# A change to a kernel

A Trainium2 kernel in raw Bass for eight cores. Each change is traced through the code before it is run; then its result is given, and at the end why.

## The reference

~~~python
import jax, jax.numpy as jnp
from jax import lax
import numpy as np
D_MODEL = 2048
BATCH = 8
SEQ = 2048
DEPTH = 2
GRID_W = 64
CTX_LEN = 256
N_MIXERS = 2
N_SUB = 3
D_FF = 5632
MACARON = 0.5
LRU_WIDTH = D_MODEL
LRU_HEADS = 16
LRU_BLOCK = LRU_WIDTH // LRU_HEADS
CONV_W = 4
RG_C = 8.0
N_FGROUPS = 8
FGROUP = D_MODEL // N_FGROUPS
N_REC = (DEPTH + 1) // 2
N_FOU = DEPTH // 2
EPS = 1e-6
kernel_name = 'hybrid_rglru_fnet_macaron_dit'
def rmsnorm(x, g):
    xf = x.astype(jnp.float32)
    y = xf * lax.rsqrt(jnp.mean(xf * xf, axis=-1, keepdims=True) + EPS)
    return (y * g.astype(jnp.float32)).astype(x.dtype)
def modulate(h, shift, scale):
    return h * (1 + scale) + shift
def adaln(cvec, w, b):
    m = (jax.nn.silu(cvec) @ w + b)[:, None, :]
    return jnp.split(m, 3 * N_SUB, axis=-1)
def swiglu(h, w_in, w_out):
    gate, up = jnp.split(h @ w_in, 2, axis=-1)
    return (jax.nn.silu(gate) * up) @ w_out
def ffn_sublayer(x, g_pre, g_post, shift, scale, gate, w_in, w_out):
    y = swiglu(modulate(rmsnorm(x, g_pre), shift, scale), w_in, w_out)
    return x + MACARON * gate * rmsnorm(y, g_post)
def centred_dwconv(v, w, b, axis):
    n = v.shape[axis]
    left = CONV_W // 2
    pad = [(0, 0)] * v.ndim
    pad[axis] = (left, CONV_W - 1 - left)
    vp = jnp.pad(v, pad)
    out = b
    for k in range(CONV_W):
        out = out + w[k] * lax.slice_in_dim(vp, k, k + n, axis=axis)
    return out
def block_diag(v, w, b):
    bsz, n, r = v.shape
    y = jnp.einsum('blhi,hij->blhj', v.reshape(bsz, n, LRU_HEADS, LRU_BLOCK), w)
    return y.reshape(bsz, n, r) + b
def rglru_coeffs(v, wa, ba, wx, bx, lam):
    r = jax.nn.sigmoid(block_diag(v, wa, ba)).astype(jnp.float32)
    i = jax.nn.sigmoid(block_diag(v, wx, bx)).astype(jnp.float32)
    log_a = -RG_C * r * jax.nn.softplus(-lam.astype(jnp.float32))
    a = jnp.exp(log_a)
    mult = jnp.sqrt(-jnp.expm1(2.0 * log_a))
    return a, mult * i * v.astype(jnp.float32)
def linear_scan(a, b, h0, reverse):
    def comb(lhs, rhs):
        a1, b1 = lhs
        a2, b2 = rhs
        return a1 * a2, a2 * b1 + b2
    a_cum, b_cum = lax.associative_scan(comb, (a, b), axis=1, reverse=reverse)
    return a_cum * h0[:, None, :] + b_cum
def rglru_mixer(h_lat, h_ctx, rows, w_in, conv_w, conv_b, gate_w, gate_b, lam, w_out, need_ctx_out):
    bsz, n, _ = h_lat.shape
    g_lat, v_lat = jnp.split(h_lat @ w_in, 2, axis=-1)
    v_lat = centred_dwconv(v_lat.reshape(bsz, rows, GRID_W, LRU_WIDTH), conv_w, conv_b, axis=2)
    v_lat = v_lat.reshape(bsz, n, LRU_WIDTH)
    v_ctx = centred_dwconv(h_ctx @ w_in[:, LRU_WIDTH:], conv_w, conv_b, axis=1)
    zeros = jnp.zeros((bsz, LRU_WIDTH), jnp.float32)
    y_lat = jnp.zeros((bsz, n, LRU_WIDTH), jnp.float32)
    y_ctx = jnp.zeros(v_ctx.shape, jnp.float32)
    for d, reverse in enumerate((False, True)):
        a_c, b_c = rglru_coeffs(v_ctx, gate_w[d, 0], gate_b[d, 0], gate_w[d, 1], gate_b[d, 1], lam[d])
        h_c = linear_scan(a_c, b_c, zeros, reverse)
        h_end = h_c[:, 0] if reverse else h_c[:, -1]
        a_l, b_l = rglru_coeffs(v_lat, gate_w[d, 0], gate_b[d, 0], gate_w[d, 1], gate_b[d, 1], lam[d])
        y_lat = y_lat + linear_scan(a_l, b_l, h_end, reverse)
        if need_ctx_out:
            y_ctx = y_ctx + h_c
    out_lat = (jax.nn.gelu(g_lat) * y_lat.astype(h_lat.dtype)) @ w_out
    out_ctx = None
    if need_ctx_out:
        g_ctx = h_ctx @ w_in[:, :LRU_WIDTH]
        out_ctx = (jax.nn.gelu(g_ctx) * y_ctx.astype(h_ctx.dtype)) @ w_out
    return out_lat, out_ctx
def fourier_mixer(h, w_out):
    bsz, n, _ = h.shape
    hg = h.reshape(bsz, n, N_FGROUPS, FGROUP).astype(jnp.float32)
    f = jnp.fft.fftn(hg, axes=(1, 3), norm='ortho').real
    return f.reshape(bsz, n, D_MODEL).astype(h.dtype) @ w_out
def setup_inputs(seed: int = 0) -> dict:
    key = jax.random.key(seed)
    ks = jax.random.split(key, 20)
    f32 = jnp.float32
    x = jax.random.normal(ks[0], (BATCH, SEQ, D_MODEL), f32)
    c = jax.random.normal(ks[1], (BATCH, D_MODEL), f32)
    ctx = jax.random.normal(ks[2], (BATCH, CTX_LEN, D_MODEL), f32)
    c_ctx = jax.random.normal(ks[3], (D_MODEL,), f32)
    mod_w = jax.random.normal(ks[4], (DEPTH, D_MODEL, 3 * N_SUB * D_MODEL), f32) * (0.5 * D_MODEL ** -0.5)
    mod_b = jax.random.normal(ks[5], (DEPTH, 3 * N_SUB * D_MODEL), f32) * 0.01
    norm_g = 1.0 + 0.01 * jax.random.normal(ks[6], (DEPTH, 2 * N_SUB, D_MODEL), f32)
    ffn_w_in = jax.random.normal(ks[7], (DEPTH, 2, D_MODEL, 2 * D_FF), f32) * D_MODEL ** -0.5
    ffn_w_out = jax.random.normal(ks[8], (DEPTH, 2, D_FF, D_MODEL), f32) * D_FF ** -0.5
    rec_w_in = jax.random.normal(ks[9], (N_REC, D_MODEL, 2 * LRU_WIDTH), f32) * D_MODEL ** -0.5
    rec_conv_w = jax.random.normal(ks[10], (N_REC, CONV_W, LRU_WIDTH), f32) * CONV_W ** -0.5
    rec_conv_b = jax.random.normal(ks[11], (N_REC, LRU_WIDTH), f32) * 0.01
    rec_gate_w = jax.random.normal(ks[12], (N_REC, 2, 2, LRU_HEADS, LRU_BLOCK, LRU_BLOCK), f32) * LRU_BLOCK ** -0.5
    rec_gate_b = jax.random.normal(ks[13], (N_REC, 2, 2, LRU_WIDTH), f32) * 0.01
    a_target = jax.random.uniform(ks[14], (N_REC, 2, LRU_WIDTH), f32, minval=0.9, maxval=0.999)
    s = a_target ** (1.0 / RG_C)
    rec_lam = jnp.log(s) - jnp.log1p(-s)
    rec_w_out = jax.random.normal(ks[15], (N_REC, LRU_WIDTH, D_MODEL), f32) * LRU_WIDTH ** -0.5
    fou_w_out = jax.random.normal(ks[16], (N_FOU, D_MODEL, D_MODEL), f32) * D_MODEL ** -0.5
    return {'x': x, 'c': c, 'ctx': ctx, 'c_ctx': c_ctx, 'mod_w': mod_w, 'mod_b': mod_b,
            'norm_g': norm_g, 'ffn_w_in': ffn_w_in, 'ffn_w_out': ffn_w_out,
            'rec_w_in': rec_w_in, 'rec_conv_w': rec_conv_w, 'rec_conv_b': rec_conv_b,
            'rec_gate_w': rec_gate_w, 'rec_gate_b': rec_gate_b, 'rec_lam': rec_lam,
            'rec_w_out': rec_w_out, 'fou_w_out': fou_w_out}
def reference(x, c, ctx, c_ctx, mod_w, mod_b, norm_g, ffn_w_in, ffn_w_out, rec_w_in, rec_conv_w,
              rec_conv_b, rec_gate_w, rec_gate_b, rec_lam, rec_w_out, fou_w_out):
    rows = x.shape[1] // GRID_W
    last_rec = ((DEPTH - 1) // N_MIXERS) * N_MIXERS
    for i in range(DEPTH):
        is_rec = (i % N_MIXERS) == 0
        j = i // N_MIXERS
        ctx_used = i <= last_rec
        ctx_full = i < last_rec
        g = norm_g[i]
        sh1, sc1, gt1, sh2, sc2, gt2, sh3, sc3, gt3 = adaln(c, mod_w[i], mod_b[i])
        x = ffn_sublayer(x, g[0], g[1], sh1, sc1, gt1, ffn_w_in[i, 0], ffn_w_out[i, 0])
        hc = None
        if ctx_used:
            m_ctx = adaln(c_ctx[None], mod_w[i], mod_b[i])
            ctx = ffn_sublayer(ctx, g[0], g[1], m_ctx[0], m_ctx[1], m_ctx[2], ffn_w_in[i, 0], ffn_w_out[i, 0])
            hc = modulate(rmsnorm(ctx, g[2]), m_ctx[3], m_ctx[4])
        hx = modulate(rmsnorm(x, g[2]), sh2, sc2)
        if is_rec:
            y, yc = rglru_mixer(hx, hc, rows, rec_w_in[j], rec_conv_w[j], rec_conv_b[j], rec_gate_w[j],
                                rec_gate_b[j], rec_lam[j], rec_w_out[j], ctx_full)
        else:
            y = fourier_mixer(hx, fou_w_out[j])
            yc = fourier_mixer(hc, fou_w_out[j]) if ctx_full else None
        x = x + gt2 * rmsnorm(y, g[3])
        x = ffn_sublayer(x, g[4], g[5], sh3, sc3, gt3, ffn_w_in[i, 1], ffn_w_out[i, 1])
        if ctx_full:
            ctx = ctx + m_ctx[5] * rmsnorm(yc, g[3])
            ctx = ffn_sublayer(ctx, g[4], g[5], m_ctx[6], m_ctx[7], m_ctx[8], ffn_w_in[i, 1], ffn_w_out[i, 1])
    return x
~~~

## The kernel

This version passes the check below. Parts that the changes do not touch are left out, as marked.

~~~python
import math
from contextlib import ExitStack
import numpy as np
import ml_dtypes
import concourse.bass as bass
import concourse.mybir as mybir
from concourse.bass_utils import run_bass_kernel_spmd
F32 = mybir.dt.float32
BF16 = mybir.dt.bfloat16
AF = mybir.ActivationFunctionType
ALU = mybir.AluOpType
D = 2048
KC = 16
SEQ = 2048
TT = 512
NT = 4
CTX = 256
DFF = 5632
JC = 44
EPS = 1e-6
# ... lines 21 to 27 stand in the diff
        self.name = name
        self.w = None
        self.r = []
class Sched:
    def __init__(self, nc):
        self.nc = nc
        self.es = ExitStack()
        self.eng = {"pe": nc.tensor, "act": nc.scalar, "dve": nc.vector,
                    "pool": nc.gpsimd, "sp": nc.sync}
# ... lines 37 to 41 left out
        self.sb_off = SB_BASE
        self.sb_top = SB_LIMIT
# ... lines 44 to 49 left out
    def sbuf(self, name, shape, dtype):
        esz = 2 if dtype == BF16 else 4
        nbytes = int(np.prod(shape[1:])) * esz
        nbytes = (nbytes + 63) // 64 * 64
        self.uid += 1
        t = self.nc.alloc_sbuf_tensor_at(f"{name}_{self.uid}", list(shape), dtype, offset=self.sb_off)
        self.sb_off += nbytes
        assert self.sb_off <= self.sb_top, (name, self.sb_off, self.sb_top)
        return t
    def alias(self, name, shape, dtype, offset):
        self.uid += 1
        return self.nc.alloc_sbuf_tensor_at(f"{name}_{self.uid}", list(shape), dtype, offset=offset)
# ... lines 62 to 77 left out
        self.sb_off = m
# ... lines 79 to 101 left out
    def op(self, stream, fn, reads=(), writes=()):
        self._deps(stream, reads, writes)
        ins = fn(self.eng[stream])
        key = "E_" + stream
        self.cnt[key] += 1
        ins.then_inc(self.sems[key], 1)
        ev = (key, self.cnt[key])
        self._commit(ev, reads, writes)
        return ev
    def dma(self, stream, dsem, fn, reads=(), writes=()):
        self._deps(stream, reads, writes)
        key = "D_" + dsem
        sem = self._sem(key)
        inss = fn(self.eng[stream])
        if not isinstance(inss, (list, tuple)):
            inss = [inss]
        for ins in inss:
            ins.then_inc(sem, 16)
            self.cnt[key] += 16
        ev = (key, self.cnt[key])
        self._commit(ev, reads, writes)
        return ev
# ... lines 124 to 135 left out
class Ring:
    def __init__(self, S, name, n, shape, dtype):
        self.name = name
        self.n = n
        self.bufs, self.offs = [], []
        for i in range(n):
            self.offs.append(S.sb_off)
            self.bufs.append(S.sbuf(f"{name}{i}", shape, dtype))
        self.res = [Res(f"{name}{i}") for i in range(n)]
        self.i = 0
    def next(self):
        k = self.i % self.n
        self.i += 1
        return self.bufs[k], self.res[k], f"{self.name}{k}"
def mm_group(e, out, pairs):
    n = len(pairs)
    ins = None
    for i, (l, r) in enumerate(pairs):
        ins = e.matmul(out, l, r, start=(i == 0), stop=(i == n - 1))
    return ins
def build(nsub=6):
# ... lines 157 to 174 left out
    xs = nc.dram_tensor("xs", [KC, 128, SEQ], F32, kind="Internal").ap()
# ... lines 176 to 180 left out
    wpm = nc.dram_tensor("wpm", [KC, 128, 8, 2, 128], BF16, kind="Internal").ap()
    rsd = nc.dram_tensor("rsd", [NT + 1, 128, TT], F32, kind="Internal").ap()
    ysd = nc.dram_tensor("ysd", [KC, 128, TT], F32, kind="Internal").ap()
    S = Sched(nc)
    PA = S.es.enter_context(nc.psum_tensor("PA", [128, 2048], F32))
    PB = S.es.enter_context(nc.psum_tensor("PB", [128, 2048], F32))
    rPA = [Res(f"pa{i}") for i in range(4)]
    rPB = [Res(f"pb{i}") for i in range(4)]
    bank = lambda P, b, n=512: P[:, b * 512:b * 512 + n]
    def dres(name, ntile):
        return [[Res(f"{name}{t}_{m}") for m in range(KC)] for t in range(ntile)]
    r_xT, r_xs, r_out = dres("xT", NT), dres("xs", NT), dres("out", NT)
    r_ctxT, r_ctxs = dres("ctxT", 1), dres("ctxs", 1)
    r_zs = [Res(f"zs{c}") for c in range(KC)]
    r_rsd = [Res(f"rsd{t}") for t in range(NT + 1)]
    vecs = S.sbuf("vecs", [128, NV], F32)
# ... lines 197 to 202 stand in the diff
    coef = S.sbuf("coef", [128, 64], F32)
    r_vecs, r_mods, r_der, r_const, r_scb, r_coef = Res(), [Res(), Res()], Res(), Res(), Res(), Res()
# ... lines 205 to 210 stand in the diff
        return vecs[:, base + idx:base + idx + 1]
    def modcol(l, q, kc, which):
        i = (q * 16 + kc) * 2 + which
        return mods[l][:, i:i + 1]
    def modvec(l, q, which):
        t = mods[l]
        a = t[:, 0:1]
        return bass.AP(a.tensor, a.offset + q * 32 + which, [list(a.ap[0]), [2, 16]])
    def dercol(l, s, which, kind, kc):
        i = ((l * 3 + s) * 2 + which) * 32 + kind * 16 + kc
        return der[:, i:i + 1]
    def adaln_evac(l, a, b):
        n = b - a
        for which in range(2):
            def ev(e, which=which):
                t = mods[l][:, 0:1]
                o = bass.AP(t.tensor, t.offset + 2 * a + which, [list(t.ap[0]), [2, n]])
                p = PB[:, 1536:1537]
                pi = bass.AP(p.tensor, p.offset + 2 * a + which, [list(p.ap[0]), [2, n]])
                return e.tensor_tensor(out=o, in0=pi, in1=vecs[:, V_MODB + l * 144 + a:V_MODB + l * 144 + b],
                                       op=ALU.add)
            S.op("dve", ev, reads=[r_modps, r_vecs], writes=[r_mods[l]])
    def der_scale(l, s):
        q0 = 3 * s
        for which in range(2):
            def da(e, which=which):
                i0 = ((l * 3 + s) * 2 + which) * 32
                return e.scalar_tensor_tensor(
                    out=der[:, i0:i0 + 16], in0=modvec(l, q0 + 1, which), scalar=1.0,
                    in1=vecs[:, V_NG + (l * 6 + 2 * s) * 16:V_NG + (l * 6 + 2 * s) * 16 + 16],
                    op0=ALU.add, op1=ALU.mult)
            S.op("dve", da, reads=[r_mods[l], r_vecs], writes=[r_der])
    def der_gate(l, s):
        q0 = 3 * s
        gc = 0.5 if s != 1 else 1.0
        for which in range(2):
            def dg(e, which=which):
                i0 = ((l * 3 + s) * 2 + which) * 32 + 16
                return e.scalar_tensor_tensor(
                    out=der[:, i0:i0 + 16], in0=modvec(l, q0 + 2, which), scalar=gc,
# ... lines 251 to 258 left out
    def alloc_common(W, n_xinA=3):
        W.xy = S.sbuf("xy", [128, KC, TT], F32)
        W.r_xy = [Res(f"xy{m}") for m in range(KC)]
        W.rs = S.sbuf("rs", [128, TT], F32)
        W.r_rs = Res("rs")
        W.rsq = S.sbuf("rsq", [128, TT], F32)
        W.r_rsq = Res("rsq")
# ... lines 266 to 272 stand in the diff
        W.r_hb = [[Res(f"hb{h}_{k}") for k in range(KC)] for h in range(2)]
        W.pre_alt = 0
        if n_xinA > 3:
            W.rs2 = S.sbuf("rs2", [128, TT], F32)
            W.r_rs2 = Res("rs2")
    M_BASE = S.mark()
    WC = Work()
    alloc_common(WC)
    def start(jobs):
# ... lines 282 to 284 left out
        W = WC
        xb1 = S.sbuf("xb1", [128, KC, TT], F32)
        r_xb1 = [Res(f"xb1{m}") for m in range(KC)]
        wm = Ring(S, "wm", 8, [128, 16 * 128], BF16)
        X = [(W.xy, W.r_xy, W.rs, W.r_rs), (xb1, r_xb1, W.rsq, W.r_rsq)]
        seq = [q * 16 + kc for kc in range(KC) for q in range(2)]
        wq = []
        def load(i):
            if i < len(seq):
                buf, rb, dn = wm.next()
                S.dma("pool", dn, lambda e: e.dma_start(out=buf[:], in_=modw[0, seq[i]], max_dma_last_dim=8192), writes=[rb])
                wq.append((buf, rb))
        for i in range(8):
            load(i)
        for p in range(4):
            for h in range(2):
                xt, rx = X[h][0], X[h][1]
                src, r_src, t0, ti = jobs[h][0], jobs[h][1], jobs[h][4], jobs[h][6]
# ... lines 303 to 305 left out
        for kc in range(KC):
            for h in range(2):
                xt, rx = X[h][0], X[h][1]
# ... lines 309 to 312 left out
        def mod_mm(kc):
            for q in range(2):
                buf, rb = wq.pop(0)
                P, b, rpm = pmb[kc % 6]
# ... lines 317 to 321 left out
        def mod_ev(kc):
            for q in range(2):
                idx = q * 16 + kc
                P, b, rpm = pmb[kc % 6]
# ... lines 326 to 330 left out
            for which in range(2):
                i0 = which * 32 + kc
                S.op("dve", lambda e, i0=i0, kc=kc, which=which: e.tensor_scalar(
                    out=der[:, i0:i0 + 1], in0=mods[0][:, (16 + kc) * 2 + which:(16 + kc) * 2 + which + 1],
                    scalar1=1.0, scalar2=vecs[:, V_NG + kc:V_NG + kc + 1], op0=ALU.add, op1=ALU.mult),
# ... lines 336 to 338 left out
        for h in range(2):
            rs_, r_rs_ = X[h][2], X[h][3]
            S.op("pe", lambda e, h=h: mm_group(e, bank(PA, h), [(ones[:], W.hb[:, kc, h * TT:(h + 1) * TT])
                                                                for kc in range(KC)]),
                 reads=[r_const] + W.r_hb[h], writes=[rPA[h]])
            S.op("act", lambda e, h=h, rs_=rs_: e.activation(out=rs_[:], in_=bank(PA, h), func=AF.Sqrt, bias=epsb[:],
                                                             scale=1.0 / D), reads=[rPA[h], r_const], writes=[r_rs_])
            S.op("dve", lambda e, rs_=rs_: e.reciprocal(out=rs_[:], in_=rs_[:]), reads=[r_rs_], writes=[r_rs_])
        for kc in range(KC):
            if kc + 2 < KC:
                mod_mm(kc + 2)
            for h in range(2):
                xt, rx, rs_, r_rs_ = X[h]
                S.op("dve", lambda e, xt=xt, rs_=rs_, kc=kc: e.tensor_tensor(
                    out=xt[:, kc, :], in0=xt[:, kc, :], in1=rs_[:], op=ALU.mult), reads=[r_rs_], writes=[rx[kc]])
            mod_ev(kc)
            for h in range(2):
                xt, rx, rs_, r_rs_ = X[h]
                S.op("act", lambda e, xt=xt, kc=kc, h=h: e.activation(
                    out=W.hb[:, kc, h * TT:(h + 1) * TT], in_=xt[:, kc, :], func=AF.Identity, bias=modcol(0, 0, kc, 0),
                    scale=dercol(0, 0, 0, 0, kc)), reads=[rx[kc], r_der, r_mods[0]], writes=[W.r_hb[h][kc]])
# ... lines 360 to 365 stand in the diff
        def load(m):
            xb, rx, dn = W.xin.next()
            S.dma("sp", dn, lambda e: e.dma_start(out=xb[:, :T], in_=src[m, :, t0:t0 + T]),
                  reads=[r_src[m]], writes=[rx])
            loads[m] = (xb, rx, dn)
        def step_r():
            S.op("act", lambda e: e.activation(out=W.rsq[:, :T], in_=bank(PB, sbank, T), func=AF.Sqrt,
                                               bias=epsb[:], scale=1.0 / D),
                 reads=[rPB[sbank], r_const], writes=[W.r_rsq])
            S.op("dve", lambda e: e.reciprocal(out=W.rsq[:, :T], in_=W.rsq[:, :T]), reads=[W.r_rsq],
                 writes=[W.r_rsq])
        def mk(m):
            def f():
                if m == 0:
                    for i in range(dpp):
                        load(i)
                if m + dpp < KC:
                    load(m + dpp)
                xb, rx, dn = loads.pop(m)
                S.op("dve", lambda e: e.tensor_tensor(out=W.xy[:, m, :T], in0=W.xy[:, m, :T], in1=W.rsq[:, :T],
                                                      op=ALU.mult),
                     reads=[W.r_rsq], writes=[W.r_xy[m]])
                S.op("dve", lambda e: e.scalar_tensor_tensor(
                    out=xb[:, :T], in0=W.xy[:, m, :T], scalar=dercol(l, s, which, 1, m), in1=xb[:, :T],
                    op0=ALU.mult, op1=ALU.add), reads=[W.r_xy[m], r_der], writes=[rx])
# ... lines 391 to 417 stand in the diff
        rs_, r_rs_ = (W.rs, W.r_rs) if alt == 0 else (W.rs2, W.r_rs2)
        def load(tag, kc):
            xb, rx, dn = W.xinA.next()
            S.dma("sp", dn, lambda e: e.dma_start(out=xb[:, :T], in_=src[kc, :, t0:t0 + T]),
                  reads=[r_src[kc]], writes=[rx])
            loads[(tag, kc)] = (xb, rx)
        def mkA(kc):
            def f():
# ... lines 426 to 430 left out
                xb, rx = loads.pop(("A", kc))
                S.op("act", lambda e: e.activation(out=dst(kc), in_=xb[:, :T], func=AF.Square),
                     reads=[rx], writes=[r_dst(kc)])
            return f
        def step_r():
            for i in range(dp):
                load("B", i)
            if stored is not None:
# ... lines 439 to 449 stand in the diff
                if kc + dp < KC:
                    load("B", kc + dp)
                xb, rx = loads.pop(("B", kc))
                S.op("dve", lambda e: e.tensor_tensor(out=xb[:, :T], in0=xb[:, :T], in1=rs_[:, :T], op=ALU.mult),
                     reads=[r_rs_], writes=[rx])
                S.op("act", lambda e: e.activation(
                    out=dst(kc), in_=xb[:, :T], func=AF.Identity,
                    bias=modcol(l, 3 * s, kc, which), scale=dercol(l, s, which, 0, kc)),
                    reads=[rx, r_der, r_mods[l]], writes=[r_dst(kc)])
            return f
        return ([mkA(kc) for kc in range(KC)] if stored is None else []) + [step_r] + [mkB(kc) for kc in range(KC)]
    def pre_pipeline(W, jobs_args, carry=None):
        lists = [pre_steps(W, *a, alt=i % 2, stored=i) for i, a in enumerate(jobs_args)]
        main = [st for L in lists[:-1] for st in L]
        carry = list(carry) if carry else []
        while carry:
            carry.pop(0)()
            main.pop(0)()
        for st in main + lists[-1]:
            st()
    cache_res = {}
    WP = [(0, 16), (16, 32), (32, 44)]
    def get_cache_res(l, f):
        if (l, f) not in cache_res:
            cache_res[(l, f)] = dict(win=[Res(f"winc{l}{f}_{j}") for j in range(2 * JC)],
# ... lines 475 to 478 left out
    def preconv_tasks(l, f, do_in, do_out):
        cr = get_cache_res(l, f)
        tasks = []
        def mk(src, dstc, r):
            def t():
                k = pc_i[0] % len(pc_slots)
                pc_i[0] += 1
                S.dma("pool", f"pc{k}", lambda e: e.dma_start(out=dstc, in_=src, max_dma_last_dim=8192),
                      writes=[r, pc_slots[k]])
            return t
# ... lines 489 to 497 left out
    def half_pre(W, l, s, half, h):
        (src, r_src, dst, r_dd, t0, T, ti, which) = half
        return pre_steps(W, src, r_src[ti], t0, T, l, s, which, stored=(None if l == 0 and s == 0 else ti),
                         dst=lambda kc, T=T: W.hb[:, kc, h * TT:h * TT + T], r_dst=lambda kc: W.r_hb[h][kc])
# ... lines 502 to 507 left out
    class Feed:
        def __init__(self, tasks):
            self.t = list(tasks)
            self.n = len(self.t)
        def to(self, num, den):
            left = self.n - (self.n * min(num, den)) // den
            while len(self.t) > left:
                self.t.pop(0)()
    r_wpm = [Res(f"wpm{g}") for g in range(8)]
# ... lines 517 to 534 left out
    def ffn(l, f, jobs, wi_modes, bg=None, conv=None, wp=False, carry=None, pre_done=False, before_last_y=None, next_pre=None,
# ... lines 536 to 541 left out
        W = WC
# ... lines 543 to 548 left out
        aux = [S.sbuf("aux", [128, 16 * 128], BF16)] + [
            S.alias(f"auxh{i}", [128, 16 * 128], BF16, hid_off + (JC - 4 + 2 * i) * 2 * TT * 2) for i in range(2)]
        r_aux = [[Res("aux")]] + [[r_hid[h][JC - 4 + 2 * i + j] for h in range(2) for j in range(2)] for i in range(2)]
        auxf = [S.alias(f"auxf{i}", [128, 512], F32, aux_off + 2048 * i) for i in range(2)]
        r_auxf = [Res("auxf0"), Res("auxf1")]
        def l_cast(src):
            return lambda buf, rb, dn: S.dma("pool", dn, lambda e: e.dma_start(out=buf[:], in_=src, max_dma_last_dim=8192),
                                             writes=[rb])
        def l_store(i):
            def fn(buf, rb, dn):
                l_cast(win[l, f, i])(buf, rb, dn)
                S.dma("sp", dn + "s", lambda e: e.dma_start(out=winc[l, f, i], in_=buf[:]), reads=[rb],
                      writes=[cr["win"][i]])
            return fn
        def l_bf(src, r, w=2048):
            return lambda buf, rb, dn: S.dma("pool", dn, lambda e: e.dma_start(out=buf[:, :w], in_=src), reads=[r],
                                             writes=[rb])
        loads = []
        for ji, job in enumerate(jobs):
            for i in range(2 * JC):
                loads.append({"cache": lambda i: l_bf(winc[l, f, i], cr["win"][i]), "store": l_store,
                              "cast": lambda i: l_cast(win[l, f, i])}[wi_modes[ji]](i))
            for h in range(len(job)):
                for m in range(KC):
                    for i, (ka, kb) in enumerate(WP):
# ... lines 574 to 582 stand in the diff
                    st()
        posts = list(carry) if carry else []
        for fn in (conv.pop(-1, [])):
            fn()
        ws = Stream("ws", 5, loads)
        ada_todo = []
        ada_q = []
        ada_i = [0]
        def ada_load(k):
            if ada_todo:
                (al, ai) = ada_todo.pop(0)
                S.dma("pool", f"aux{k}", lambda e: e.dma_start(out=aux[k][:], in_=modw[al, ai], max_dma_last_dim=8192),
                      writes=r_aux[k])
                ada_q.append((ai, k))
        def ada_step():
            ai, k = ada_q.pop(0)
            S.op("pe", lambda e: mm_group(e, PB[:, 1536 + ai * 2:1536 + ai * 2 + 2],
                                          [(aux[k][:, j * 128:(j + 1) * 128], scb[:, 2 * j:2 * j + 2]) for j in range(KC)]),
                 reads=r_aux[k] + [r_scb], writes=[r_modps])
            ada_load(k)
        wpt = [(g, c4) for g in range(8) for c4 in range(4)] if wp else []
        def wp_load(g, c4):
            for i in range(2):
                S.dma("sp", f"auxf{i}", lambda e, i=i: e.dma_start(
                    out=auxf[i][:], in_=fouw[g, i, :, c4 * 512:(c4 + 1) * 512]), writes=[r_auxf[i]])
# ... lines 608 to 620 stand in the diff
            wp_load(*wpt[0])
        for ji, job in enumerate(jobs):
            nh = len(job)
            T = job[0][5]
            bx, by = bg.get(ji, ((), ()))
            nada = len(bx)
            done = 0
# ... lines 628 to 630 left out
            fp, fc = Feed(posts), Feed(conv.get(ji, ()))
            for j in range(JC):
                fp.to(j + 1, JC)
                fc.to(j + 1, JC)
# ... lines 635 to 637 left out
                for p in range(2):
                    buf, rb = ws.get()
                    for h in range(nh):
                        pb = 2 * p + bk(h)
                        S.op("pe", lambda e, buf=buf, pb=pb, h=h: mm_group(
                            e, bank(PA, pb, T), [(buf[:, k * 128:(k + 1) * 128], hb[:, k, h * TT:h * TT + T])
                                                 for k in range(KC)]),
                            reads=[rb] + r_hb[h], writes=[rPA[pb]])
# ... lines 646 to 649 left out
                for h in range(nh):
                    pb = bk(h)
                    tb, rt, _ = W.tmp.next()
                    S.op("act", lambda e, tb=tb, pb=pb: e.activation(out=tb[:, :T], in_=bank(PA, pb, T), func=AF.Silu),
                         reads=[rPA[pb]], writes=[rt])
                    S.op("dve", lambda e, tb=tb, pb=pb, j=j, h=h: e.tensor_tensor(
                        out=hid[:, j, h * TT:h * TT + T], in0=tb[:, :T], in1=bank(PA, 2 + pb, T), op=ALU.mult),
                        reads=[rt, rPA[2 + pb]], writes=[r_hid[h][j]])
            last = ji + 1 == len(jobs)
            if last and before_last_y is not None:
                before_last_y()
            if ji == 0 and after_first_x is not None:
                after_first_x()
            ada_todo.extend(by)
            ny, donev = len(by), 0
            ada_load(0)
            posts = []
            for h in range(nh):
                if not last:
                    pre = half_pre(W, l, s, jobs[ji + 1][h], h) if h < len(jobs[ji + 1]) else []
                elif next_pre is not None:
# ... lines 671 to 683 stand in the diff
                        def pe(e, buf=buf, pb=pb, ka=ka, kb=kb, h=h):
                            ins = None
                            for k in range(ka, kb):
                                ins = e.matmul(bank(PB, pb, T), buf[:, (k - ka) * 128:(k - ka + 1) * 128],
                                               hid[:, k, h * TT:h * TT + T], start=(k == 0), stop=(k == JC - 1))
# ... lines 689 to 709 stand in the diff
    def rec_out_setup(off):
        R = Work()
        save = S.sb_off, S.sb_top
        S.sb_off, S.sb_top = off, SB_LIMIT
        R.hbr = [S.sbuf(f"hbz{i}", [128, KC, TT], BF16) for i in range(2)]
        R.r_hbr = [[Res(f"hbz{i}_{k}") for k in range(2)] for i in range(2)]
        R.nw = 7
        R.wo = Ring(S, "wo", R.nw, [128, KC * 128], BF16)
        S.sb_off, S.sb_top = save
        R.seq = [(ti, m) for ti in range(NT) for m in range(KC)]
# ... lines 720 to 725 left out
    def rec_out_z(R, ti, lo, hi, part):
        t = REC_OD[ti]
        S.dma("sp", f"hbz{ti % 2}_{part}", lambda e: e.dma_start(
            out=R.hbr[ti % 2][:, lo:hi, :], in_=zs[lo:hi, :, t * TT:(t + 1) * TT].rearrange("c p t -> p c t")),
            reads=r_zs[lo:hi], writes=[R.r_hbr[ti % 2][part]])
    def rec_out_w(R):
        if R.li >= len(R.seq):
            return
        ti, m = R.seq[R.li]
        R.li += 1
        buf, rb, dn = R.wo.next()
# ... lines 737 to 741 left out
    def rec_out(R, next_pre=None, conv=None):
        l = 0
        W = WC
        W2 = Work()
        W2.__dict__.update(W.__dict__)
        W2.xy = S.sbuf("xyb", [128, KC, TT], F32)
        W2.r_xy = [Res(f"xyb{m}") for m in range(KC)]
        W2.rsq = S.sbuf("rsqb", [128, TT], F32)
        W2.r_rsq = Res("rsqb")
        W2.xin = Ring(S, "xinb", 6, [128, TT], F32)
# ... lines 752 to 755 left out
        EARLY = 6
        bk = [(PA, i, rPA[i]) for i in range(4)] + [(PB, i, rPB[i]) for i in range(2)]
        posts = []
        for ti, t in enumerate(REC_OD):
# ... lines 760 to 764 left out
            if ti == NT - 1 and next_pre is not None:
                posts = list(posts) + next_pre()
            fd = Feed(posts)
            pend = None
# ... lines 769 to 778 left out
            for m in range(KC):
                if ti > 0:
                    fd.to(m + 1, KC)
                P, b, rb_ = bk[m] if ti == 0 and m < EARLY else bk[4 + m % 2]
                if m not in part:
                    part[m] = R.q.pop(0)
                    mm(m, P, b, rb_, 0, KC)
                else:
                    mm(m, P, b, rb_, KC - 1, KC)
                if ti == 0:
                    S.dma("sp", f"mx{m % 4}", lambda e, m=m: e.dma_start(out=mixc[m], in_=part[m][0][:]),
                          reads=[part[m][1]], writes=[R.r_mixc[m], R.r_mx[m % 4]])
                rec_out_w(R)
                if ti < NT - 1:
                    conv(ti, m)
                if pend is not None:
                    pend()
                S.op("act", lambda e, m=m, P=P, b=b: e.activation(out=Wt.xy[:, m, :], in_=bank(P, b), func=AF.Copy),
                     reads=[rb_], writes=[Wt.r_xy[m]])
                sb, rsq, _ = W.sq2.next()
                S.op("act", lambda e, sb=sb, P=P, b=b: e.activation(out=sb[:], in_=bank(P, b), func=AF.Square),
                     reads=[rb_], writes=[rsq])
                def stat(m=m, sb=sb, rsq=rsq):
                    S.op("pe", lambda e: e.matmul(bank(PB, 2), ones[:], sb[:], start=(m == 0), stop=(m == KC - 1)),
                         reads=[rsq, r_const], writes=[rPB[2]])
# ... lines 804 to 810 stand in the diff
        W.__dict__.update(WC.__dict__)
        W.xinA = Ring(S, "xinB", 10, [128, TT], F32)
        W.rs2 = S.sbuf("rs2", [128, TT], F32)
        W.r_rs2 = Res("rs2")
        return W
    def rglru(carry=None, next_pre=None):
# ... lines 817 to 824 left out
        W = mixer_pre_work()
        r_hxt = [[Res(f"hx{t}_{k}") for k in range(KC)] for t in range(NT)]
        pre_pipeline(W, [(xs, r_xs[t], t * TT, TT, l, 1, 0,
                          (lambda kc, t=t: hx[:, kc, t * TT:(t + 1) * TT]), (lambda kc, t=t: r_hxt[t][kc]))
                         for t in range(NT)] +
# ... lines 830 to 834 left out
        wi = Ring(S, "wi", 3, [128, 16 * 128], BF16)
# ... lines 836 to 870 left out
        def load_w():
            if wi_i[0] >= len(wseq):
                return
            c, which = wseq[wi_i[0]]
            wi_i[0] += 1
            buf, rb, dn = wi.next()
# ... lines 877 to 883 left out
        def proj(w, tt, dst, rd, k0=0, k1=KC):
# ... lines 885 to 995 left out
        CT = KC + 2
        for _ in range(3):
# ... lines 998 to 1009 left out
        R = rec_out_setup(top0 - KC * SEQ * 2)
# ... lines 1011 to 1056 left out
        for st in ("sp", "pool"):
            S._wait(st, ("E_pe", S.cnt["E_pe"]))
        rec_out_z(R, 0, 0, KC - 1, 0)
        for _ in range(R.nw):
# ... lines 1061 to 1064 left out
        for st in ("act", "dve", "sp"):
            for key in ("E_act", "E_dve", "E_pool"):
                S._wait(st, (key, S.cnt[key]))
        S.reset(m0)
        S.sb_top = top0 - KC * SEQ * 2
        posts = rec_out(R, next_pre=next_pre, conv=lambda ti, m: pct.to(KC * 3 * KC + (CT - KC) * (ti * KC + m + 1), CT * 3 * KC))
        S.reset(m0)
        S.sb_top = top0
        return posts
    def fourier(carry=None, next_pre=None):
# ... lines 1075 to 1085 left out
        W = mixer_pre_work()
# ... lines 1087 to 1092 left out
        def ld(t, kc):
            xb, rx, dn = W.xinA.next()
# ... lines 1095 to 1097 left out
        def steps(pi):
# ... lines 1099 to 1106 left out
            for kc in range(KC):
                def b(kc=kc):
# ... lines 1109 to 1113 left out
                    for i, t in enumerate(TP[pi]):
                        xb, rx = q.pop(("B", i, kc))
# ... lines 1116 to 1152 left out
        for st in s0 + s1:
# ... lines 1154 to 1252 left out
        W = WC
        low = S.sb_top
        S.sb_off, S.sb_top = topx, top0
        W2 = Work()
        W2.__dict__.update(W.__dict__)
        W2.xy = S.sbuf("xyb", [128, KC, TT], F32)
        W2.r_xy = [Res(f"xyb{m}") for m in range(KC)]
        W2.rsq, W2.r_rsq = W.rs, W.r_rs
# ... lines 1261 to 1265 left out
        W2.xin = Ring(S, "xin2", 3, [128, TT], F32)
# ... lines 1267 to 1272 left out
        S.sb_off, S.sb_top = m0, low
        posts, np_ = [], []
        for kt in (1, 0):
            ta, tb = ((1, 2), (0, 3))[kt == 0]
            k0 = kt * 512
            fd = Feed(posts)
            pend = []
            for m in range(KC):
                wb, rw, dn = wr.next()
# ... lines 1282 to 1299 left out
                pend = []
                fd.to(m + 2, KC)
                u, ru, _ = ub.next()
# ... lines 1303 to 1311 left out
                S.op("dve", lambda e, u=u, VP=VP, vb_=vb_, ya=ya: e.tensor_tensor(
                    out=ya, in0=u[:], in1=bank(VP, vb_), op=ALU.add), reads=[ru, rV], writes=[rya])
# ... lines 1314 to 1317 left out
                if kt == 1:
# ... lines 1319 to 1321 left out
                    S.op("act", lambda e, m=m, yb=yb: e.activation(out=yb[:, 0:1], in_=PA[:, 512 + m:513 + m],
                                                                   func=AF.Copy), reads=[rPA[1]], writes=[ryb])
                else:
                    S.op("act", lambda e, m=m, yb=yb: e.activation(out=yb[:, 0:1], in_=y15[:, m:m + 1], func=AF.Copy),
                         reads=[r_y15], writes=[ryb])
                    S.dma("sp", ydn + "s", lambda e, yb=yb, m=m: e.dma_start(out=ysd[m], in_=yb), reads=[ryb],
                          writes=[r_ysd[m]])
                for (y_, ry_, sbk) in ((ya, rya, 2), (yb, ryb, 3)):
                    q_, rq_, _ = fsq.next()
                    S.op("act", lambda e, q_=q_, y_=y_: e.activation(out=q_[:], in_=y_, func=AF.Square),
                         reads=[ry_], writes=[rq_])
                    def stat(m=m, q_=q_, rq_=rq_, sbk=sbk):
                        S.op("pe", lambda e: e.matmul(bank(PB, sbk), ones[:], q_[:], start=(m == 0), stop=(m == KC - 1)),
                             reads=[rq_, r_const], writes=[rPB[sbk]])
                    pend.append(stat)
# ... lines 1337 to 1344 stand in the diff
                if next_pre is not None:
# ... lines 1346 to 1353 stand in the diff
        S.reset(m0)
        S.sb_top = top0
        return pa + [back] + pb_
    def xjobs(src, r_src, dst, r_dst, od=(0, 1, 2, 3)):
        hs = [(src, r_src, dst, r_dst, t * TT, TT, t, 0) for t in od]
        return [hs[0:2], hs[2:4]]
    final = lambda k: (outT, r_out) if nsub == k else (xs, r_xs)
# ... lines 1361 to 1373 left out
    if nsub >= 2:
        d3, rd3 = final(3)
        j3 = xjobs(xs, r_xs, d3, rd3, (0, 3, 1, 2))
# ... lines 1377 to 1400 left out
    for st in carry:
        st()
    S.barrier()
    if nsub in (2, 5):
        m0 = S.mark()
        cp = Ring(S, "cp", 2, [128, SEQ], F32)
        for m in range(KC):
            b, rb, dn = cp.next()
# ... lines 1409 to 1495 left out
~~~

## The check

Each version is built for the chip and then run in the instruction-level simulator with its race detector on. The run must end, and the outputs must be finite and agree with the reference within bounds. A version can fail by a data race, a semaphore race, a deadlock, NaN or inf, wrong values, a read of memory that it has not written, or a refusal by the build. The simulator fills memory that was never written with NaN and refuses most reads of bytes that still belong to an earlier tile.

## Change 1, to the kernel above

~~~diff
--- before.py
+++ after.py
@@ -21,7 +21,7 @@
 NV = 688
 V_C, V_MODB, V_NG, V_GB, V_LAM, V_CW, V_CB = 0, 32, 320, 512, 576, 608, 672
 SB_BASE = 16384 + 128
-SB_LIMIT = 228992
+SB_LIMIT = 229312
 class Res:
     __slots__ = ("name", "w", "r")
     def __init__(self, name=""):
@@ -197,6 +197,7 @@
     mods = [S.sbuf(f"mods{l}", [128, 288], F32) for l in range(2)]
     der = S.sbuf("der", [128, 384], F32)
     ones = S.sbuf("ones", [128, 128], BF16)
+    ones32 = S.sbuf("ones32", [128, 128], F32)
     epsb = S.sbuf("epsb", [128, 1], F32)
     oneb = S.sbuf("oneb", [128, 1], F32)
     scb = S.sbuf("scb", [128, 32], BF16)
@@ -205,6 +206,7 @@
     r_modps = Res("modps")
     S.dma("sp", "vecs", lambda e: e.dma_start(out=vecs[:], in_=vecs_d), writes=[r_vecs])
     S.op("dve", lambda e: e.memset(ones[:], 1.0), writes=[r_const])
+    S.op("dve", lambda e: e.memset(ones32[:], 1.0), writes=[r_const])
     S.op("dve", lambda e: e.memset(epsb[:], EPS), writes=[r_const])
     S.op("dve", lambda e: e.memset(oneb[:], 1.0), writes=[r_const])
     def vcol(base, idx):
@@ -266,7 +268,10 @@
         W.tmp = Ring(S, "tmp", 2, [128, TT], F32)
         W.tmpb = [S.alias(f"tmpb{i}", [128, 1024], BF16, W.tmp.offs[i]) for i in range(2)]
         W.sq2 = Ring(S, "sq2", 2, [128, TT], BF16)
-        W.sqp = Ring(S, "sqp", 2, [128, TT], BF16)
+        off = S.sb_off
+        W.sqf = S.sbuf("sqf", [128, TT], F32)
+        W.sqb = S.alias("sqb", [128, TT], BF16, off)
+        W.r_sqf = Res("sqf")
         W.xin = Ring(S, "xin", 3, [128, TT], F32)
         W.xinA = Ring(S, "xinA", n_xinA, [128, TT], F32)
         W.hb = S.sbuf("hb", [128, KC, 2 * TT], BF16)
@@ -360,6 +365,22 @@
         S.reset(m0)
         return None
     r_rsd_q = Res("rsdq")
+    def square_sum(W, x, rx, acc, m, T):
+        P, b, rb = acc[:3]
+        if m == 0:
+            S.op("act", lambda e: e.activation(out=bank(P, b, T), in_=x, func=AF.Square), reads=rx, writes=[rb])
+            return
+        S.op("act", lambda e: e.activation(out=W.sqf[:, :T], in_=x, func=AF.Square), reads=rx, writes=[W.r_sqf])
+        S.op("dve", lambda e: e.tensor_tensor(out=bank(P, b, T), in0=W.sqf[:, :T], in1=bank(P, b, T), op=ALU.add),
+             reads=[W.r_sqf], writes=[rb])
+    def sum_copy(W, acc, T):
+        P, b, rb = acc[:3]
+        S.op("act", lambda e: e.activation(out=W.sqf[:, :T], in_=bank(P, b, T), func=AF.Copy), reads=[rb],
+             writes=[W.r_sqf])
+    def sum_mm(W, to, T):
+        P, b, rb = to
+        S.op("pe", lambda e: e.matmul(bank(P, b, T), ones32[:], W.sqf[:, :T], start=True, stop=True),
+             reads=[W.r_sqf, r_const], writes=[rb])
     def post_steps(W, src, r_src, dst, r_dstd, t0, T, l, s, which, sbank=2, st=None):
         loads = {}
         dpp = W.xin.n - 3 if W.xin.n >= 6 else W.xin.n - 1
@@ -391,27 +412,34 @@
                 S.dma("sp", dn + "s", lambda e: e.dma_start(out=dst[m, :, t0:t0 + T], in_=xb[:, :T]),
                       reads=[rx], writes=[r_dstd[m]])
                 if st is not None:
+                    if st[4] is not None:
+                        square_sum(W, xb[:, :T], [rx], st, m, T)
+                        return
                     flush()
-                    sb, rsq, _ = W.sqp.next()
-                    S.op("act", lambda e: e.activation(out=sb[:, :T], in_=xb[:, :T], func=AF.Square), reads=[rx],
-                         writes=[rsq])
-                    pend.append((m, sb, rsq))
+                    S.op("act", lambda e: e.activation(out=W.sqb[:, :T], in_=xb[:, :T], func=AF.Square), reads=[rx],
+                         writes=[W.r_sqf])
+                    pend.append((m, W.sqb, W.r_sqf))
             return f
         pend = []
         def flush():
-            P, b, rb, _ = st
+            P, b, rb = st[:3]
             while pend:
                 m, sb, rsq = pend.pop(0)
                 S.op("pe", lambda e: e.matmul(bank(P, b, T), ones[:], sb[:, :T], start=(m == 0), stop=(m == KC - 1)),
                      reads=[rsq, r_const], writes=[rb])
         def fin():
-            P, b, rb, t = st
+            P, b, rb = st[:3] if st[4] is None else st[4]
+            t = st[3]
             S.op("act", lambda e: e.activation(out=W.rsq[:, :T], in_=bank(P, b, T), func=AF.Sqrt, bias=epsb[:],
                                                scale=1.0 / D), reads=[rb, r_const], writes=[W.r_rsq])
             S.op("dve", lambda e: e.reciprocal(out=W.rsq[:, :T], in_=W.rsq[:, :T]), reads=[W.r_rsq], writes=[W.r_rsq])
             S.dma("sp", "rsd", lambda e: e.dma_start(out=rsd[t, :, :T], in_=W.rsq[:, :T]), reads=[W.r_rsq, r_rsd_q],
                   writes=[r_rsd[t], r_rsd_q])
-        return [step_r] + [mk(m) for m in range(KC)] + ([flush, fin] if st is not None else [])
+        if st is None:
+            return [step_r] + [mk(m) for m in range(KC)]
+        if st[4] is not None:
+            return [step_r] + [mk(m) for m in range(KC)] + [lambda: sum_copy(W, st, T), lambda: sum_mm(W, st[4], T), fin]
+        return [step_r] + [mk(m) for m in range(KC)] + [flush, fin]
     def pre_steps(W, src, r_src, t0, T, l, s, which, dst, r_dst, alt=0, stored=None):
         loads = {}
         dp = 3 if W.xinA.n >= 10 else 2
@@ -439,11 +467,11 @@
                 S.dma("sp", f"rsl{alt}", lambda e: e.dma_start(out=rs_[:, :T], in_=rsd[stored, :, :T]),
                       reads=[r_rsd[stored]], writes=[r_rs_])
                 return
-            S.op("pe", lambda e: mm_group(e, bank(PA, 0, T), [(ones[:], dst(kc)) for kc in range(KC)]),
-                 reads=[r_const] + [r_dst(kc) for kc in range(KC)], writes=[rPA[0]])
-            S.op("act", lambda e: e.activation(out=rs_[:, :T], in_=bank(PA, 0, T), func=AF.Sqrt,
+            S.op("pe", lambda e: mm_group(e, bank(PA, 3, T), [(ones[:], dst(kc)) for kc in range(KC)]),
+                 reads=[r_const] + [r_dst(kc) for kc in range(KC)], writes=[rPA[3]])
+            S.op("act", lambda e: e.activation(out=rs_[:, :T], in_=bank(PA, 3, T), func=AF.Sqrt,
                                                bias=epsb[:], scale=1.0 / D),
-                 reads=[rPA[0], r_const], writes=[r_rs_])
+                 reads=[rPA[3], r_const], writes=[r_rs_])
             S.op("dve", lambda e: e.reciprocal(out=rs_[:, :T], in_=rs_[:, :T]), reads=[r_rs_], writes=[r_rs_])
         def mkB(kc):
             def f():
@@ -574,9 +602,11 @@
                         loads.append(l_bf(woutc[l, f, m, :, ka * 128:kb * 128], cr["wout"][m][i], (kb - ka) * 128))
         def mk_post(half, inside):
             (src, r_src, dst, r_dd, t0, T, ti, which) = half
-            P, b, rb = (PA, 1, rPA[1]) if inside else (PB, 0, rPB[0])
-            return post_steps(W, src, r_src[ti], dst, r_dd[ti], t0, T, l, s, which,
-                              st=None if (l, f) == (1, 1) else (P, b, rb, NT if which else ti))
+            st = (PA, 0, rPA[0]) if inside else (PB, 0, rPB[0])
+            to = (PA, 1, rPA[1]) if inside else (PB, 1, rPB[1])
+            return [lambda: sum_mm(W, (PB, 2, rPB[2]), T)] + post_steps(
+                W, src, r_src[ti], dst, r_dd[ti], t0, T, l, s, which,
+                st=None if (l, f) == (1, 1) else st + (NT if which else ti, to))
         if not pre_done:
             for h, half in enumerate(jobs[0]):
                 for st in half_pre(W, l, s, half, h):
@@ -608,13 +638,12 @@
         def wp_step():
             g, c4 = wpt.pop(0)
             for sg, (x, y, op) in enumerate(((0, 1, ALU.add), (1, 0, ALU.subtract))):
-                k = W.tmp.i % W.tmp.n
-                _, rt, dn = W.tmp.next()
-                S.op("dve", lambda e, k=k, x=x, y=y, op=op: e.tensor_tensor(
-                    out=W.tmpb[k][:, :512], in0=auxf[x][:], in1=auxf[y][:], op=op), reads=r_auxf, writes=[rt])
-                S.dma("sp", dn + "w", lambda e, k=k, sg=sg: e.dma_start(
+                wt, rt, dn = W.sq2.next()
+                S.op("dve", lambda e, wt=wt, x=x, y=y, op=op: e.tensor_tensor(
+                    out=wt[:], in0=auxf[x][:], in1=auxf[y][:], op=op), reads=r_auxf, writes=[rt])
+                S.dma("sp", dn + "w", lambda e, wt=wt, sg=sg: e.dma_start(
                     out=wpm[c4 * 4:(c4 + 1) * 4, :, g, sg, :].rearrange("m p c -> p m c"),
-                    in_=W.tmpb[k][:, :512].rearrange("p (m c) -> p m c", c=128)), reads=[rt], writes=[r_wpm[g]])
+                    in_=wt[:].rearrange("p (m c) -> p m c", c=128)), reads=[rt], writes=[r_wpm[g]])
             if wpt:
                 wp_load(*wpt[0])
         if wpt:
@@ -671,13 +700,9 @@
                     pre = next_pre(h)
                 else:
                     pre = []
-                fp, fq = Feed(posts[3:]), Feed(pre)
-                for st in posts[:3]:
-                    st()
-                pend = None
+                posts, fq = list(posts), Feed(pre)
+                accy = (PA, 2, rPA[2])
                 for m in range(KC):
-                    fp.to(m + 1, KC)
-                    fq.to(m + 1, KC)
                     pb = m % 2
                     for i, (ka, kb) in enumerate(WP):
                         buf, rb = ws.get()
@@ -689,21 +714,26 @@
                             return ins
                         S.op("pe", pe, reads=[rb] + r_hid[h][ka:kb], writes=[rPB[pb]])
                         ws.rel()
-                    if pend is not None:
-                        pend()
+                    for _ in range(3 if m == 0 else len(posts) if m == KC - 1 else 1):
+                        if posts:
+                            posts.pop(0)()
+                    fq.to(m + 1, KC)
                     S.op("act", lambda e, m=m, pb=pb: e.activation(out=W.xy[:, m, :T], in_=bank(PB, pb, T), func=AF.Copy),
                          reads=[rPB[pb]], writes=[W.r_xy[m]])
-                    sb, rsq, _ = W.sq2.next()
-                    S.op("act", lambda e, sb=sb, pb=pb: e.activation(out=sb[:, :T], in_=bank(PB, pb, T), func=AF.Square),
-                         reads=[rPB[pb]], writes=[rsq])
-                    def stat(m=m, sb=sb, rsq=rsq):
-                        S.op("pe", lambda e: e.matmul(bank(PB, 2, T), ones[:], sb[:, :T], start=(m == 0),
-                                                      stop=(m == KC - 1)), reads=[rsq, r_const], writes=[rPB[2]])
-                    pend = stat
+                    if m == 0:
+                        S.op("act", lambda e, pb=pb: e.activation(out=bank(PA, 2, T), in_=bank(PB, pb, T), func=AF.Square),
+                             reads=[rPB[pb]], writes=[rPA[2]])
+                    else:
+                        sb, rsq, _ = W.sq2.next()
+                        S.op("act", lambda e, sb=sb, pb=pb: e.activation(out=sb[:, :T], in_=bank(PB, pb, T),
+                                                                         func=AF.Square), reads=[rPB[pb]], writes=[rsq])
+                        S.op("dve", lambda e, sb=sb: e.tensor_tensor(out=bank(PA, 2, T), in0=sb[:, :T],
+                                                                     in1=bank(PA, 2, T), op=ALU.add),
+                             reads=[rsq], writes=[rPA[2]])
                     while donev < min(ny, (ny * (h * KC + m + 1)) // (KC + nh * KC // 2 - 4)):
                         ada_step()
                         donev += 1
-                pend()
+                sum_copy(W, accy, T)
                 posts = mk_post(job[h], h + 1 < nh)
         S.reset(m0)
         return posts
@@ -804,7 +834,7 @@
                 pend = stat
             pend()
             posts = post_steps(Wt, xs, r_xs[t], xs, r_xs[t], t * TT, TT, l, 1, 0,
-                               st=((PA, 1, rPA[1]) if ti < NT - 1 else (PB, 0, rPB[0])) + (t,))
+                               st=(PA, 1, rPA[1], t, None) if ti < NT - 1 else (PB, 0, rPB[0], t, (PB, 1, rPB[1])))
         return posts
     def mixer_pre_work():
         W = Work()
@@ -1337,8 +1367,8 @@
             for f_ in pend:
                 f_()
             if kt == 1:
-                pa = post_steps(W, xs, r_xs[ta], xs, r_xs[ta], ta * TT, TT, l, 1, 0, st=(PA, 0, rPA[0], ta))
-                pb_ = post_steps(W2, xs, r_xs[tb], xs, r_xs[tb], tb * TT, TT, l, 1, 0, sbank=3, st=(PA, 0, rPA[0], tb))
+                pa = post_steps(W, xs, r_xs[ta], xs, r_xs[ta], ta * TT, TT, l, 1, 0, st=(PA, 0, rPA[0], ta, None))
+                pb_ = post_steps(W2, xs, r_xs[tb], xs, r_xs[tb], tb * TT, TT, l, 1, 0, sbank=3, st=(PA, 0, rPA[0], tb, None))
                 pa[0]()
                 pb_[0]()
                 posts = pa[1:] + pb_[1:]
@@ -1346,8 +1376,8 @@
                     np_ = next_pre()
         for st in np_:
             st()
-        pa = post_steps(W, xs, r_xs[0], xs, r_xs[0], 0, TT, l, 1, 0, st=(PB, 0, rPB[0], 0))
-        pb_ = post_steps(W, xs, r_xs[3], xs, r_xs[3], 3 * TT, TT, l, 1, 0, sbank=3, st=(PB, 0, rPB[0], 3))
+        pa = post_steps(W, xs, r_xs[0], xs, r_xs[0], 0, TT, l, 1, 0, st=(PB, 0, rPB[0], 0, (PB, 1, rPB[1])))
+        pb_ = post_steps(W, xs, r_xs[3], xs, r_xs[3], 3 * TT, TT, l, 1, 0, sbank=3, st=(PB, 0, rPB[0], 3, (PB, 1, rPB[1])))
         def back():
             S.dma("sp", "ysb", lambda e: e.dma_start(out=W.xy[:, :, :], in_=ysd.rearrange("c p t -> p c t")),
                   reads=r_ysd, writes=W.r_xy)
~~~

### Trace

1. Hunks in order.
- `SB_LIMIT` goes from 228992 to 229312.
- `ones32` (fp32, 512 B per partition) and its memset are added.
- Ring `sqp` (2×1024 B) becomes `sqf` (2048 B fp32) with `sqb` aliased onto it under one resource, `r_sqf`.
- `square_sum`, `sum_copy` and `sum_mm` are added.
- `post_steps` takes a 5-tuple `st`; `st[4]` is the bank for the summed result.
- Unstored `pre_steps` moves from PA 0 to PA 3.
- `mk_post` prepends `sum_mm` into PB 2.
- `wp_step` uses `sq2` instead of `tmpb`.
- The y loop accumulates squares in PA 2 and pops posts one at a time.
- `rec_out` and `fourier` pass 5-tuples.

2. Space. Fixed part: 16512 + 2752 (vecs) + 2304 (mods) + 1536 (der) + 256 + 512 (ones, ones32) + 3×64 + 256 (coef) = 24320. `alloc_common`: 32768 + 2048 + 2048 + 4096 + 2048 + 2048 + 6144 + 6144 + 32768 = 90112, giving 114432. In `ffn`, taking `hid` as 44×1024 bf16 = 90112, `ws` as 5×4096 = 20480, and `aux` 4096, the end is 229120. This passes the new limit by 192 and would have missed the old one by 128, which accounts for the raise. The limit 229312 stays below 224 KiB = 229376. The mixers lose 192 B net between bottom and top; `rec_out` reaches 114432 + 32768 + 2048 + 12288 = 161536 against 229312 − 65536 = 163776, but its lines 752 to 755 are left out, so no total is formed there.

3. Operand rules. `sum_mm` multiplies fp32 `ones32` by fp32 `sqf`, N ≤ 512, into one bank with `start=True`. The DVE add has one SBUF input and one PSUM input and writes fp32 PSUM; the Trainium skill's PSUM page allows one PSUM tensor input and 4-byte writes from that engine. ACT Square from PB into PA 2 also writes fp32. Accumulation by DVE does not depend on the written bits, because the add reads the bank explicitly and m = 0 overwrites it. These operands are legal.

4. Are all bytes written before they are read? `ones32` is set under `r_const`, which `sum_mm` reads; the later DVE memsets advance that resource. `sqf[:, :T]` is written by `sum_copy` or Square with the same T. Bank `[:T]` is written by ACT at m = 0 before the DVE add at m = 1. For a context tile T = 256 on both sides, since `mk_post` unpacks its own T.

5. Does a post run before the next half overwrites `xy[m]`? The list is sum_mm, step_r, mk0..mk15, sum_copy, sum_mm, fin: 21 entries. At m = 0 three are popped (through mk0), then `xy[0]` is overwritten. At m = 7, mk7 is popped, then `xy[7]` is written. By m = 14, 17 are gone, through mk14; at m = 15 `range(len(posts))` is 4 and drains mk15, sum_copy, sum_mm, fin, before the Copy into `xy[15]`. With `st` None the list has 18 entries and m = 15 pops the single mk15. The resources `r_xy[m]` order the engines.

6. Can `sqf` be overwritten between the y `sum_copy` and the first `sum_mm`? At the end of a half the previous posts have drained; `sum_copy(W, accy, T)` writes `sqf`, and the new list starts with the `sum_mm` that reads it. For the next half nothing runs before it: posts are popped before `fq`. In the next x phase `fp` is a FIFO: 21×3//44 = 1 first pops `sum_mm` at j = 2, and `wp_step` uses `sq2`. The printed `pre_steps` uses neither `sqf` nor `sqb`. With `carry`, `pre_pipeline` pops that entry first. Bodies of `before_last_y` and `after_first_x` are left out.

7. Do live sums share banks? In the y phase: matmuls PB 0/1, y sum PA 2, post sum PA 0, post result PA 1, y result PB 2, unstored pre statistics PA 3, ada PB 3. All are separate; leaving the pre at PA 0 would have broken the post sum. In the x phase: gate and up take PA, post sum PB 0, result PB 1, y result PB 2, ada PB 3. Feed drains at j = 43: 21×44//44 = 21, before the y matmuls take PB 0/1. The accumulator in PA 2 is copied to `sqf` before the next x phase writes PA 2, and `rPA[2]` orders that.

8. Are the in-place adds ordered? `writes=[rb]` names the bank also read, and ACT m = 0, DVE adds, ACT `sum_copy` all name it. `_deps` is left out; DVE chains in the same file, such as `writes=[W.r_xy[m]]` followed by `reads=[W.r_xy[m], r_der]`, need the same ordering. Square into `sqf` names `r_sqf`, the add reads it, so each next Square has a WAR wait.

9. The old path with one `sqb`: mk(m) calls `flush()` first, so PE reads square m−1, then ACT overwrites it. One buffer serializes but loses nothing. In `fourier` `posts = pa[1:] + pb_[1:]` finishes pa's flush and fin before pb_ uses PA 0 and `sqb`; both W2 copies carry the same `r_sqf`.

10. The tuples: `st[:3] if st[4] is None else st[4]` unpacks three values either way, and every printed caller passes five fields. In the closing `pa + [back] + pb_`, pa reads PB 1 in fin before pb_ reuses PB 0/1; this carry has 41 steps, all drained by j = 43.

11. Does the longer carry outrun `main`? 21 carry steps against the many 17-step lists of `lists[:-1]`; the carried tile being the last list is implied by that split. Its fin then precedes `lists[-1]`'s load of `rsd`. The caller lines for the fourier carry are left out.

12. `wp_step`: `wt` is 512 bf16, the same width as the former `tmpb[k][:, :512]`; `rt` of `sq2` orders the DMA read against later DVE or ACT writes.

13. Deadlock: each new wait refers to an event issued earlier in emission order, so no cycle forms from printed lines.

14. Weighing: no fault was found. The riskiest access is `sqf` shared by y sums and post sums; it is closed by the drain at `m == KC - 1` and by `sum_mm` standing first in `mk_post`. Remaining doubt lies in the tight space of the mixers and unseen lines. The forecast is a pass.

Verdict before the run: it passes the check (chance of passing: 85 in 100).

### Result

The version passed the check. It also gave the right result on a Trainium2 chip.

## Why change 1 passed

A near version gave wrong values:

~~~text
output 0 (8, 2048, 2048): relative error 1.426e-01 (under 2e-2 is asked for); farthest at (5, 336, 2030): 0.4771333932876587 for -3.1123077869415283
~~~

From that version to this one:

~~~diff
--- before.py
+++ after.py
@@ -468,9 +468,9 @@
                       reads=[r_rsd[stored]], writes=[r_rs_])
                 return
-            S.op("pe", lambda e: mm_group(e, bank(PA, 0, T), [(ones[:], dst(kc)) for kc in range(KC)]),
-                 reads=[r_const] + [r_dst(kc) for kc in range(KC)], writes=[rPA[0]])
-            S.op("act", lambda e: e.activation(out=rs_[:, :T], in_=bank(PA, 0, T), func=AF.Sqrt,
+            S.op("pe", lambda e: mm_group(e, bank(PA, 3, T), [(ones[:], dst(kc)) for kc in range(KC)]),
+                 reads=[r_const] + [r_dst(kc) for kc in range(KC)], writes=[rPA[3]])
+            S.op("act", lambda e: e.activation(out=rs_[:, :T], in_=bank(PA, 3, T), func=AF.Sqrt,
                                                bias=epsb[:], scale=1.0 / D),
-                 reads=[rPA[0], r_const], writes=[r_rs_])
+                 reads=[rPA[3], r_const], writes=[r_rs_])
             S.op("dve", lambda e: e.reciprocal(out=rs_[:, :T], in_=rs_[:, :T]), reads=[r_rs_], writes=[r_rs_])
         def mkB(kc):
@@ -639,11 +639,10 @@
             g, c4 = wpt.pop(0)
             for sg, (x, y, op) in enumerate(((0, 1, ALU.add), (1, 0, ALU.subtract))):
-                k = W.tmp.i % W.tmp.n
-                _, rt, dn = W.tmp.next()
-                S.op("dve", lambda e, k=k, x=x, y=y, op=op: e.tensor_tensor(
-                    out=W.tmpb[k][:, :512], in0=auxf[x][:], in1=auxf[y][:], op=op), reads=r_auxf, writes=[rt])
-                S.dma("sp", dn + "w", lambda e, k=k, sg=sg: e.dma_start(
+                wt, rt, dn = W.sq2.next()
+                S.op("dve", lambda e, wt=wt, x=x, y=y, op=op: e.tensor_tensor(
+                    out=wt[:], in0=auxf[x][:], in1=auxf[y][:], op=op), reads=r_auxf, writes=[rt])
+                S.dma("sp", dn + "w", lambda e, wt=wt, sg=sg: e.dma_start(
                     out=wpm[c4 * 4:(c4 + 1) * 4, :, g, sg, :].rearrange("m p c -> p m c"),
-                    in_=W.tmpb[k][:, :512].rearrange("p (m c) -> p m c", c=128)), reads=[rt], writes=[r_wpm[g]])
+                    in_=wt[:].rearrange("p (m c) -> p m c", c=128)), reads=[rt], writes=[r_wpm[g]])
             if wpt:
                 wp_load(*wpt[0])
~~~

The weak spot is bank PA 0 in the y phase of the first FFN sublayer. The posts of half 0 run inside the y loop of half 1, and `mk_post` puts their running square sum in `(PA, 0, rPA[0])`, where DVE adds to it step by step. The same loop feeds `pre_steps` of the next job. Only for `l == 0 and s == 0` is `stored` None, so `step_r` issues `mm_group` with `start=True`. The line that keeps it right is `bank(PA, 3, T)`.

The near version used PA 0. Its 33 pre steps reach `step_r` at m = 8: 33×9//16 = 18, against 16 popped at m = 7. By then mk0 to mk8 have squared into PA 0. The matmul replaces those nine squares by the already summed statistic of another tile; mk9 to mk15 add seven more, and `sum_mm` sums over 128 partitions again. A wrong `rsd` is stored. `rPA[0]` orders every access, so no race appears, only wrong values: 1.426e-01. Row 336 lies in tile 0, which fits, but the scan and the Fourier mixer carry an error to other rows too, and the first FFN's job list is not printed, so that link is only likely. The kernel before the change kept its inside sum in PA 1, which left PA 0 free. The other hunk, in `wp_step`, does not explain the values: the near version's lines there are those of the kernel before the change, which passed, and `rt` orders their buffer. The rule comes from the code: a sum that lives across steps and fills its bank owns it.

The trace in hindsight. The forecast was right. Step 7 decided it: it listed the live sums by bank and said "leaving the pre at PA 0 would have broken the post sum", which is the near version's fault. Step 14 named `sqf` as the riskiest access instead, a less exposed place. Recounted: 229120 bytes against 229312, 21 post steps, 18 without statistics, 41 in the fourier carry. Step 2 rested on the unprinted shape of `hid`, step 8 on `_deps`, step 11 partly on a guess about which tile is carried. The pass settles the space doubt and, for the simulator, the ordering; the correct chip run supports both there.

To carry over. When a sum that was closed by one matmul group becomes a running total in a PSUM bank, list every step interleaved during its life, including ones active only for one layer, and check that none writes that bank, since correct ordering hides the loss.
